# A change to a kernel

A Trainium2 kernel in Tile. Each change is traced through the code before it is run; then its result is given, and at the end why.

## The inputs

From the reference program:

~~~python
D_MODEL = 1024
BATCH = 1
SEQ = 256
DEPTH = 1
A_HEADS = 8
A_HEAD_DIM = 64
IDX_HEADS = 8
IDX_DIM = 64
TOPK_MAX = 256
B_HEADS = 8
Q_LORA = 384
KV_LORA = 256
QK_NOPE = 64
QK_ROPE = 32
V_DIM = 64
ROPE_THETA = 10000.0
Q_BLOCK = 128
N_EXPERTS = 32
TOP_K = 4
D_FF = 1024
SWIGLU_LIMIT = 7.0
SWIGLU_ALPHA = 1.702
DN_ALPHA = (2 * DEPTH) ** 0.25
DN_BETA = (8 * DEPTH) ** -0.25
LN_EPS = 1e-5
RMS_EPS = 1e-6
A_WIDTH = A_HEADS * A_HEAD_DIM
B_WIDTH = B_HEADS * V_DIM
SPLITS = (A_WIDTH, A_WIDTH, A_WIDTH, IDX_HEADS * IDX_DIM, IDX_DIM, IDX_HEADS,
          Q_LORA, KV_LORA, QK_ROPE, 2 * D_MODEL)
D_IN = sum(SPLITS)
kernel_name = "hybrid_dsa_mla_gated_moe_deepnorm"
_drawn_inputs = setup_inputs
def setup_inputs(seed: int = 0) -> dict:
    key = jax.random.key(seed)
    ks = jax.random.split(key, 24)
    f32 = jnp.float32
    L = DEPTH
    def nrm(k, shape, scale):
        return jax.random.normal(k, shape, f32) * scale
    x = nrm(ks[0], (BATCH, SEQ, D_MODEL), 1.0)
    start = jax.random.randint(ks[1], (BATCH, 1), 0, 4096, dtype=jnp.int32)
    positions = start + jnp.arange(SEQ, dtype=jnp.int32)[None, :]
    return {
        "x": x,
        "positions": positions,
        "w_in": nrm(ks[2], (L, D_MODEL, D_IN), D_MODEL ** -0.5),
        "b_gate": nrm(ks[3], (L, 2 * D_MODEL), 0.1),
        "rms_cq": 1.0 + nrm(ks[4], (L, Q_LORA), 0.01),
        "rms_ckv": 1.0 + nrm(ks[5], (L, KV_LORA), 0.01),
        "w_uq": nrm(ks[6], (L, Q_LORA, B_HEADS * (QK_NOPE + QK_ROPE)), Q_LORA ** -0.5),
        "w_ukv": nrm(ks[7], (L, KV_LORA, B_HEADS * (QK_NOPE + V_DIM)), KV_LORA ** -0.5),
        "w_o_a": nrm(ks[8], (L, A_WIDTH, D_MODEL), A_WIDTH ** -0.5),
        "w_o_b": nrm(ks[9], (L, B_WIDTH, D_MODEL), B_WIDTH ** -0.5),
        "w_out": nrm(ks[10], (L, D_MODEL, D_MODEL), D_MODEL ** -0.5 * DN_BETA),
        "ln1_g": 1.0 + nrm(ks[11], (L, D_MODEL), 0.01),
        "ln1_b": nrm(ks[12], (L, D_MODEL), 0.01),
        "w_router": nrm(ks[13], (L, D_MODEL, N_EXPERTS), D_MODEL ** -0.5),
        "b_router": nrm(ks[14], (L, N_EXPERTS), 0.01),
        "w_up": nrm(ks[15], (L, N_EXPERTS, D_MODEL, 2 * D_FF), D_MODEL ** -0.5),
        "b_up": nrm(ks[16], (L, N_EXPERTS, 2 * D_FF), 0.01),
        "w_down": nrm(ks[17], (L, N_EXPERTS, D_FF, D_MODEL), D_FF ** -0.5 * DN_BETA),
        "b_down": nrm(ks[18], (L, N_EXPERTS, D_MODEL), 0.01),
        "ln2_g": 1.0 + nrm(ks[19], (L, D_MODEL), 0.01),
        "ln2_b": nrm(ks[20], (L, D_MODEL), 0.01),
    }
def setup_inputs(seed=0):
    import zlib
    import numpy as np
    out = dict(_drawn_inputs(seed))
    spreads = {}
    factors = {'b_gate': 4.568,
     'rms_cq': 8.0,
     'rms_ckv': 8.0,
     'ln1_b': 2.691,
     'b_router': 3.155,
     'b_up': 8.0,
     'b_down': 8.0,
     'ln2_g': 5.675,
     'ln2_b': 5.898}
    for name, (base, spread) in spreads.items():
        noise = np.random.default_rng([zlib.crc32(name.encode()), seed]).standard_normal(out[name].shape)
        drawn = base * np.exp(spread * noise) if base else spread * noise
        out[name] = __import__('jax').numpy.asarray(drawn.astype(out[name].dtype))
    for name, factor in factors.items():
        out[name] = (out[name] * factor).astype(out[name].dtype)
    return out
~~~

## The kernel

This version passes the check below. Parts that the changes do not touch are left out, as marked.

~~~python
import math
from contextlib import ExitStack, nullcontext
import concourse.bass as bass
import concourse.tile as tile
from concourse import mybir
from concourse.bass import ds
from concourse.masks import make_identity
from concourse._compat import with_exitstack
F32 = mybir.dt.float32
F32R = mybir.dt.float32r
BF16 = mybir.dt.bfloat16
EN = mybir.EngineType
I32 = mybir.dt.int32
AF = mybir.ActivationFunctionType
OP = mybir.AluOpType
AX = mybir.AxisListType
PSUM = bass.MemoryType.PSUM
P = 128
D = 1024
T = 256
NT = T // P
KD = D // P
AH, AD = 8, 64
NSEL = 64
BH, QL, KVL, NOPE, ROPE, VD = 8, 384, 256, 64, 32, 64
NE, TOPK, FF = 32, 4, 1024
CAP = 64
# ... lines 28 to 40 left out
HALF_PI = math.pi / 2
ORDER = """
k0 tab ki qi00 qi01 kr qi10 lat0 lat1 qi11 lat2 uq00 lat3 ix00 lat4 ix10 norms uq01 ix01 causal kn kb0 vb0
uq10 ix11 kb1 sb01 sb00 vb1 qa10 uq11 sb10 tb00 qa00 qa11 ka00 tb01 ka10 tb10 tk0 mb0 tk1 ka01 qa01 mb1 ka11
sb11 tb11 mb2 va mb3 g20 sa00 g00 sa01 sa10 ta00 ta10 ta01 sa11 ta11 g01 ma0 ma1 g21 g70 g71 g40 ma2 ma3 g41
g50 g51 g10 g60 g11 | g30 g61 g31
"""
POOL = "1 4 5 10 14 15 17 18 19 21 22 29 36 38 40 41 43"
FLIP = 1
@with_exitstack
def decoder_layer(ctx: ExitStack, tc: tile.TileContext, A, dbg=None):
    nc = tc.nc
    te, ve, se, ge, sy = nc.tensor, nc.vector, nc.scalar, nc.gpsimd, nc.sync
    cst = ctx.enter_context(tc.tile_pool(name="cst", bufs=1))
    ring1 = ctx.enter_context(tc.tile_pool(name="ring1", bufs=NR1))
    ps4 = ctx.enter_context(tc.tile_pool(name="ps4", bufs=2, space=PSUM))
    ps2 = ctx.enter_context(tc.tile_pool(name="ps2", bufs=2, space=PSUM))
    ps1 = ctx.enter_context(tc.tile_pool(name="ps1", bufs=2, space=PSUM))
    def pair():
        return ps4.tile([P, 2, 512], F32, name="pair")
    def bank():
        return ps2.tile([P, 512], F32, name="bank")
# ... lines 63 to 74 stand in the diff
    def dump(name, ap):
        if dbg is not None and name in dbg:
            sy.dma_start(dbg[name], ap)
    pre = tc.alloc_tile_pool(name="pre", bufs=1)
    src = tc.alloc_tile_pool(name="src", bufs=1)
    work = tc.alloc_tile_pool(name="work", bufs=2)
    att = tc.alloc_tile_pool(name="att", bufs=1)
    soon = tc.alloc_tile_pool(name="soon", bufs=1)
    xt = slot().rearrange("p (k t) -> p k t", k=KD)
    w0 = slot()
    sy.dma_start(w0[:, :D], A["w_pre"][0][:, :D])
    for i in range(4):
        sy.dma_start(xt[:, 2 * i:2 * i + 2], A["xT"][:, 2 * i:2 * i + 2])
    sy.dma_start(w0[:, D:], A["w_pre"][0][:, D:])
    tmp1 = att.tile([P, 4, T], F32, name="tmp1", tag="v", bufs=2)
    tmp2 = att.tile([P, 4, T], F32, name="tmp2", tag="v", bufs=2)
    pos_i = tmp1[:, 0].bitcast(I32)
    cc = cst.tile([P, 5], F32, name="cc")
    sy.dma_start(cc, A["consts"])
    sy.dma_start(pos_i, A["positions"].to_broadcast([P, T]))
    vecs = cst.tile([21, P], F32, name="vecs")
    sy.dma_start(vecs[0:16], A["b_gate"].rearrange("(a p) -> a p", p=P))
    sy.dma_start(vecs[16:19], A["rms_cq"].rearrange("(a p) -> a p", p=P))
    sy.dma_start(vecs[19:21], A["rms_ckv"].rearrange("(a p) -> a p", p=P))
    def load(i, k, n=2048):
        if i == 0:
            t = w0
        else:
            t = slot()
            sy.dma_start(t[:, :n], A["w_pre"][i][:, :n])
        return t[:, :n].rearrange("p (k c) -> p k c", k=k)
    xh = src.tile([P, KD, T], F32R, name="xh")
    xl = src.tile([P, KD, T], F32R, name="xl")
    flip, spare, aside = [0], [], [int(i) for i in POOL.split()]
    def part(w, a, k, to=None):
# ... lines 110 to 116 left out
        se.copy(hi, w[:, a])
        (ge if flip[0] in aside else ve).tensor_sub(lo, w[:, a], hi.bitcast(F32))
        return [t.rearrange("p (k c) -> p k c", k=k) for t in (hi, lo)]
    def split(src, hi, lo):
        se.copy(hi, src)
        ve.tensor_sub(lo, src, hi.bitcast(F32))
    def mm3(out, lhs, rhs, start, stop):
        te.matmul(out, lhs[0], rhs[0], start=start, stop=False)
        te.matmul(out, lhs[0], rhs[1], start=False, stop=False)
        te.matmul(out, lhs[1], rhs[0], start=False, stop=stop)
    def mm8(out, lhs, rhs, n=KD):
        for k in range(n):
            te.matmul(out, lhs(k), rhs(k), start=(k == 0), stop=(k == n - 1))
    ident = cst.tile([P, P], F32, name="ident")
    make_identity(nc, ident)
# ... lines 132 to 143 left out
    se.activation(warm, mhalf[:, 0:1], AF.Sin)
# ... lines 145 to 148 left out
    idle = misc()
    for _ in range(20):
        te.matmul(idle[:, :P], ones, ones, start=True, stop=True)
    vecT = cst.tile([P, 21], F32, name="vecT")
    pv = misc()
    te.transpose(pv[:, :21], vecs, ident[:21, :21])
    ve.tensor_copy(vecT, pv[:, :21])
    def xproj(out, w):
        for k in range(KD):
            mm3(out, (w[0][:, k], w[1][:, k]), (xh[:, k], xl[:, k]), k == 0, k == KD - 1)
# ... lines 159 to 169 left out
    np_all = (slice(0, P), slice(0, 2))
    def rot():
        return soon.tile([P, 2, T], F32, name="rot", bufs=5)
    def rows_of(r):
        return slice(64 * (r % 2), 64 * (r % 2) + 64)
    def scores(b, S, q, k):
        big = pair().rearrange("p a (r t) -> p r a t", t=T)
# ... lines 177 to 195 left out
    held = {}
    def half_proj(i, a):
        if a == 0:
            held[i] = bank().rearrange("p (a t) -> p a t", a=2), load(i, 2)
        ps, w = held[i]
        xproj(ps[:, a], part(w, a, KD))
        return ps
    def keys_first():
        for a in range(2):
            ps = half_proj(0, a)
        se.copy(kr_in, ps[:, 1:2])
        held["ki"] = ps
    def rotary_tables():
# ... lines 209 to 211 left out
        ve.tensor_scalar(ang[:, 0], pos, cc[:, 0:1], None, op0=OP.mult)
        ve.tensor_scalar(ang[:, 1], pos, cc[:, 1:2], None, op0=OP.mult)
        rn = tmp2[:, 0:2]
        ve.tensor_scalar(rn, ang, 1.0 / (2 * math.pi), MAGIC, op0=OP.mult, op1=OP.add)
        ve.tensor_scalar(rn, rn, MAGIC, None, op0=OP.subtract)
        for c in (C1, C2, C3):
            ve.scalar_tensor_tensor(ang, rn, -c, ang, op0=OP.mult, op1=OP.add)
        rc = tmp2[:, 2:4]
        ve.tensor_scalar(rn, ang, HALF_PI, -2 * math.pi, op0=OP.is_gt, op1=OP.mult)
        ve.scalar_tensor_tensor(rc, ang, HALF_PI, rn, op0=OP.add, op1=OP.add)
        for i, (src, j) in enumerate(((rc, 0), (ang, 0), (rc, 1), (ang, 1))):
            d = tr_[:, i] if i < 2 else trb[:, i - 2, 0]
            ve.tensor_scalar(d, src[:, j], PI_IN, -PI_IN, op0=OP.min, op1=OP.max)
            se.activation(d, d, AF.Sin)
            if i % 2:
                ve.tensor_scalar(d, d, cc[:, 2:3], None, op0=OP.mult)
    def indexer_key():
        rope(held["ki"][:, 0:1], 1, tab_a(1), [(kim, (slice(0, P), slice(0, 1)))])
    def rope_key():
        kr = work.tile([P, T], F32, name="kr", tag="sq")
        rope(kr_in, 1, [trb[:, i, 0:1] for i in range(2)],
             [(kr[:, None, :], (slice(0, P), slice(0, 1)))])
        for c in range(2):
            hs = slice(64 - 64 * c, 96 - 64 * c)
            se.copy(kbv[hs, :, c], kr[hs, None, :].to_broadcast([32, 4, T]))
        wiT = work.tile([64, T], F32, name="wiT", tag="sq")
        ve.tensor_scalar(wiT[32:40], kr_in[32:40, 0], 8 ** -0.5, None, op0=OP.mult)
        pt = misc()
        for b in range(NT):
            te.transpose(pt[:, 8 * b:8 * b + 8], wiT[32:40, b * P:(b + 1) * P], ident[32:40, 32:40])
# ... lines 242 to 260 left out
    def index_scores(b, g):
# ... lines 262 to 267 left out
        se.activation(rel[:, :, :S].rearrange("p (r a) t -> p r a t", a=2), bg[:, :, :, :S], AF.Relu,
                      scale=AD ** -0.5)
        for r in range(4):
            hd = 4 * g + r
            if hd == 0:
                ve.tensor_scalar(sc[:, :S], rel[:, r, :S], wi[:, b, 0:1], None, op0=OP.mult)
            else:
                ve.scalar_tensor_tensor(sc[:, :S], rel[:, r, :S], wi[:, b, hd:hd + 1], sc[:, :S],
                                        op0=OP.mult, op1=OP.add)
    def selection(b):
# ... lines 278 to 281 left out
        for _ in range(NSEL // 8):
# ... lines 283 to 285 left out
        ve.tensor_scalar(mbias[b], sc[:, :S], -2.9e38, -BIG, op0=OP.is_gt, op1=OP.mult)
# ... lines 287 to 293 left out
    def latent(i):
        if i == 0:
            held["ss"] = misc()
        if i % 2 == 0:
            held["lat"] = load(3 + i // 2, 2) if i < 4 else load(5, 1, 1024)
        ps = bank()
        xproj(ps[:, :T], part(held["lat"], i % 2, KD))
        sq = held["sq", i] = work.tile([P, T], F32, name="sq")
        se.activation(sq, ps[:, :T], AF.Square)
        g = vecT[:, 16 + i:17 + i]
        se.activation(ch[:, i], ps[:, :T], AF.Copy, scale=g)
        ve.scalar_tensor_tensor(cl[:, i], ps[:, :T], g, ch[:, i].bitcast(F32), op0=OP.mult, op1=OP.subtract)
        if i:
            square(i - 1)
    def latent_norms():
        square(4)
        ssv = held["ss"][:, :4].rearrange("p (b j) -> p b j", b=NT)
        for j, n in enumerate((QL, KVL)):
            ve.tensor_scalar(rs[:, :, j], ssv[:, :, j], 1.0 / n, RMS_EPS, op0=OP.mult, op1=OP.add)
        rsf = rs.rearrange("p b j -> p (b j)")
        rsqrt(rsf, rsf)
        ve.tensor_scalar(qsc[:, :, 0], rs[:, :, 0], (NOPE + ROPE) ** -0.5, None, op0=OP.mult)
        ve.tensor_scalar(qsc[:, :, 1], rs[:, :, 0], -((NOPE + ROPE) ** -0.5), None, op0=OP.mult)
        dg = held["dg"] = soon.tile([P, NT, P], F32, name="dg")
        for b in range(NT):
            ve.tensor_scalar(dg[:, b], ident, rs[:, b, 1:2], None, op0=OP.mult)
    def key_norms():
        pk = misc()
        te.matmul(pk[:, :T], ones, held["dg"].rearrange("p b t -> p (b t)"), start=True, stop=True)
        se.copy(rsk, pk[:, :T])
    def query_b(g, i):
# ... lines 325 to 327 left out
        ps = bank().rearrange("p (a t) -> p a t", a=2)
# ... lines 329 to 333 left out
    def key_b(g):
# ... lines 335 to 337 left out
        ps = bank().rearrange("p (a t) -> p a t", a=2)
# ... lines 339 to 342 left out
        for a in range(2):
            for c in range(2):
                hs = slice(64 * c, 64 * c + 64)
                ve.tensor_mul(kbm[hs, 4 * g + 2 * a + c], ps[hs, a], rsk[hs])
    def value_b(b):
        if b == 0:
            held["vb"] = att.tile([P, NT, 512], F32, name="vb", tag="v", bufs=2)
        ps = bank()
        bs = slice(b * P, (b + 1) * P)
        for j in range(2):
            mm3(ps, (ch[:, 3 + j, bs], cl[:, 3 + j, bs]), [t[:, 0, 512:] for t in held["wk"][j]], j == 0, j == 1)
        se.activation(held["vb"][:, b, :], ps, AF.Copy, scale=rs[:, b, 1:2])
    def values_a():
        held["va"] = va = att.tile([P, NT, 512], F32, name="va", tag="v", bufs=2)
        pv = [bank() for _ in range(NT)]
# ... lines 358 to 368 left out
    def softmax(name, b, q, k, bias, scale):
# ... lines 370 to 372 left out
        st = work.tile([P, 4, 4], F32, name="st")
# ... lines 374 to 391 left out
    def turned(br, g, b):
# ... lines 393 to 396 left out
        for c in range(b + 1):
# ... lines 398 to 400 left out
            dst = p0[:, 4 * g:4 * g + 4, b * P:(b + 1) * P] if c == 0 else p1[:, 4 * g:4 * g + 4, :]
# ... lines 402 to 450 left out
    per = ctx.enter_context(tc.tile_pool(name="per", bufs=1, reuse_waits="tile", side="right"))
    moe = ctx.enter_context(tc.tile_pool(name="moe", bufs=1, reuse_waits="tile", side="right"))
    ring2 = ctx.enter_context(tc.tile_pool(name="ring2", bufs=NR2, reuse_waits="tile", side="right"))
    ringx = ctx.enter_context(tc.tile_pool(name="ringx", bufs=NRX, reuse_waits="tile", side="right"))
# ... lines 455 to 457 left out
    spare.append(pieces(per.tile([P, 2, 1024], F32R, name="sh", tag="h")))
# ... lines 459 to 467 left out
    def bias_parts(name, g, out):
        rows = A["b_" + name].rearrange("e (c n) -> (e c) n", n=512)
        raw = per.tile([96, 512], F32, name="braw")
        for i in range(3):
            sy.dma_start(raw[32 * i:32 * i + 32], rows[32 * g:32 * g + 32])
        if name == "up":
# ... lines 474 to 483 left out
    bdn = per.tile([96, 2, 512], BF16, name="bdown")
    def next_bup(g):
        bup[g] = per.tile([96, 512], BF16, name="bup", bufs=2)
        bias_parts("up", g, bup[g])
    lnp = per.tile([96, P], BF16, name="lnp")
    pick = per.tile([96, 32], BF16, name="pick")
    for i in range(3):
        ve.tensor_copy(pick[32 * i:32 * i + 32], ident[32 * i:32 * i + 32, 32 * i:32 * i + 32])
    spare.append(pieces(moe.tile([P, 2, 1024], F32R, name="sy", tag="y")))
    spare.append(pieces(per.tile([P, 2, 1024], F32R, name="sacc", tag="acc")))
    def router_tables():
        pt = misc()
        te.transpose(pt[:, :32], lnv[:32], ident[:32, :32])
        lnT = per.tile([P, 32], F32, name="lnT")
        ve.tensor_copy(lnT, pt[:, :32])
        ge.tensor_scalar(lnv, lnv, cc[:96, 4:5], None, op0=OP.mult)
        three_parts(lnv, lnp)
        wg = per.tile([P, KD, NE], F32, name="wg")
        ge.tensor_mul(wg, wr, lnT[:, 0:8, None].to_broadcast([P, KD, NE]))
        ge.tensor_mul(wr, wr, lnT[:, 8:16, None].to_broadcast([P, KD, NE]))
# ... lines 504 to 506 left out
        pt = misc()
# ... lines 508 to 511 left out
        ve.tensor_scalar(rt[:, 0], pt[:, :NE], -1.0, None, op0=OP.mult)
        ve.tensor_copy(rt[:, 1], pt[:, NE:2 * NE])
        return wg, rt, lnT
    def half(c):
        return slice(512 * c, 512 * c + 512)
    uo = [pair() for _ in range(NT)]
    def w_out(j, b, w):
        bs = slice(b * P, (b + 1) * P)
        for c in range(2):
            mm3(uo[b][:, c], (mixed_h[j % 2][:, bs], mixed_l[j % 2][:, bs]), (w[0][:, 0, half(c)], w[1][:, 0, half(c)]),
                j == 0, j == KD - 1)
    for name in later:
        steps[name]()
    src.release()
    ring4 = ctx.enter_context(tc.tile_pool(name="ring4", bufs=NR4, reuse_waits="tile", side="right"))
# ... lines 527 to 530 left out
    for j in range(KD):
        if j % 2 == 0:
            wo = load(15 + 3 * (j // 2), 2)
        ps = misc().rearrange("p (a t) -> p a t", a=2)
        w = part(wo, j % 2, KD)
# ... lines 536 to 548 left out
        if j == 3:
            xr = ringx.tile([P, NT, D], F32, name="xr", tag="x")
            for b in range(NT):
                sy.dma_start(xr[:, b, :], A["x"][b * P:(b + 1) * P, :])
        m = [moe.tile([P, T], F32R, name="m" + n, tag="pm" if n == "h" else "pgT", bufs=2) for n in "hl"]
# ... lines 554 to 557 left out
        if j in (3, 4):
            bias_parts("down", j - 3, bdn[:, j - 3])
    w = part(wu, 1, 1)
    pre.release()
    ring3 = ctx.enter_context(tc.tile_pool(name="ring3", bufs=NR3, reuse_waits="tile"))
    def bn(src, b, c):
        if c == 0:
            stats[b] = moe.tile([P, 2, 6], F32, name="bs", bufs=2)
        ve.bn_stats(out=stats[b][:, c], in_=src)
    def moments(b):
        mv = moe.tile([P, 2], F32, name="mv", bufs=2)
        ve.bn_aggr(out=mv, in_=stats[b])
        rstd = moe.tile([P, 1], F32, name="rstd", bufs=2)
        ve.tensor_scalar(rstd, mv[:, 1:2], LN_EPS, None, op0=OP.add)
        rsqrt(rstd, rstd)
        return mv[:, 0:1], rstd
    def center(dst, src, c, mean, gb):
        ve.scalar_tensor_tensor(dst, src, mean, gb(0, c), op0=OP.subtract, op1=OP.mult)
    def scale(dst, c, rstd, gb):
        ve.scalar_tensor_tensor(dst, dst, rstd, gb(1, c), op0=OP.mult, op1=OP.add)
    def shift_of(mean, rstd):
        shift = moe.tile([P, 1], F32, name="shift", bufs=2)
        ge.tensor_mul(shift, mean, rstd)
        ge.tensor_scalar(shift, shift, -1.0, None, op0=OP.mult)
        return shift
    def scale_shift_aside(dst, c, gb):
        ge.tensor_mul(dst, dst, gb(0, c))
        ge.tensor_add(dst, dst, gb(1, c))
    stats = [None] * NT
    h = per.tile([P, NT, D], F32, name="h")
    lgp = [misc()[:, :NE] for _ in range(NT)]
    uT = moe.tile([P, KD, T], F32, name="uT", tag="y")
# ... lines 590 to 593 left out
    def residual(ps, b, c):
        ve.scalar_tensor_tensor(h[:, b, half(c)], xr[:, b, half(c)], ALPHA, ps, op0=OP.mult, op1=OP.add)
    def transpose_u(b, c):
        pt = bank().rearrange("p (k t) -> p k t", k=4)
        for k in range(4):
            te.transpose(pt[:, k, :], h[:, b, (4 * c + k) * P:(4 * c + k + 1) * P], ident)
        se.copy(uT[:, 4 * c:4 * c + 4, b * P:(b + 1) * P], pt)
    def logits(b, c):
        for k in range(4 * c, 4 * c + 4):
            te.matmul(lgp[b], uT[:, k, b * P:(b + 1) * P], wg[:, k, :], start=(k == 0), stop=(k == KD - 1))
    def choose(b, mean, rstd):
        ve.scalar_tensor_tensor(lg[:, b, :NE], rt[:, 0], mean, lgp[b], op0=OP.mult, op1=OP.add)
        ve.scalar_tensor_tensor(lg[:, b, :NE], lg[:, b, :NE], rstd, rt[:, 1], op0=OP.mult, op1=OP.add)
        m8 = per.tile([P, 8], F32, name="m8", bufs=2)
        ve.max(out=m8, in_=lg[:, b])
        rep = moe.tile([P, NE + 4], F32, name="rep", bufs=2)
        ve.match_replace(out=rep, in_to_replace=m8, in_values=lg[:, b], imm_value=NEG)
        ve.tensor_scalar(msk[:, b], rep[:, :NE], -2.9e38, None, op0=OP.is_lt)
        return m8
    def gates_of(b, m8):
        sm = moe.tile([P, 4], F32, name="sm", bufs=2)
        ve.tensor_scalar(sm[:, 0:1], m8[:, 4:5], -1.0, None, op0=OP.mult)
        se.activation(gate[:, b], lg[:, b, :NE], AF.Exp, bias=sm[:, 0:1])
        ve.tensor_tensor_reduce(out=gate[:, b], in0=gate[:, b], in1=msk[:, b], scale=1.0, scalar=0.0,
                                op0=OP.mult, op1=OP.add, accum_out=sm[:, 1:2])
        ve.reciprocal(sm[:, 2:3], sm[:, 1:2])
        ve.tensor_scalar(gate[:, b], gate[:, b], sm[:, 2:3], None, op0=OP.mult)
    def select(e0):
        pm = moe.tile([P, NT, 2, CAP], F32, name="pm", bufs=2)
        for b in range(NT):
            ve.tensor_tensor(out=pm[:, b], in0=iota1[:, None, :CAP].to_broadcast([P, 2, CAP]),
                             in1=slot1[:, b, e0:e0 + 2, None].to_broadcast([P, 2, CAP]), op=OP.is_equal)
        return pm
    def shift_scale(dst, src, k, act):
        if act:
            se.activation(dst, src, AF.Identity, bias=lnT[:, 8 + k:9 + k], scale=lnT[:, k:k + 1])
        else:
            ve.tensor_scalar(dst, src, lnT[:, k:k + 1], lnT[:, 8 + k:9 + k], op0=OP.mult, op1=OP.add)
    def gather(pm, kk, some=(0, 4)):
        pt = misc().rearrange("p (k s) -> p k s", k=4)
        for k4 in range(*some):
            k = 4 * kk + k4
            for b in range(NT):
                te.matmul(pt[:, k4], h[:, b, k * P:(k + 1) * P], pm[:, b].rearrange("p e s -> p (e s)"),
                          start=(b == 0), stop=(b == NT - 1))
        return pt
    def gathered(pt, kk, act):
        xg = moe.tile([P, 4, P], F32, name="xg", bufs=2)
        for k4 in range(4):
            shift_scale(xg[:, k4], pt[:, k4], 4 * kk + k4, act(k4))
        return xg
    def put_bias(out, rows, n, stride):
        for i in range(2):
            m = n + stride * i
            te.matmul(out[64 * i:64 * i + 64], pick[:, m:m + 1].to_broadcast([96, CAP]), rows, start=True, stop=False)
    def bias_up(ea, up):
        for c in range(4):
            put_bias(up[c % 2][:, c // 2], bup[ea // 8], 4 * (ea % 8) + c, 4)
            yield
    slot1 = per.tile([P, NT, NE], F32, name="slot1")
    nblk_i = per.tile([P, NE + 1], I32, name="nblk_i")
    def count_blocks():
        pc = bank()[:, :NE]
# ... lines 657 to 664 left out
        ve.reduce_max(out=nblk[:, NE:NE + 1], in_=nblk[:, :NE], axis=AX.X)
        ve.tensor_copy(nblk_i, nblk)
    with tc.manual_schedule(engines={EN.PE, EN.DVE, EN.Activation}):
        hb = lambda b, c: h[:, b, half(c)]
        w_out(KD - 1, 0, w)
        for c in range(2):
            residual(uo[0][:, c], 0, c)
        w_out(KD - 1, 1, w)
# ... lines 673 to 676 left out
        for c in range(2):
            bn(hb(0, c), 0, c)
        st = [moments(0)]
# ... lines 680 to 682 left out
        for c in range(2):
            bn(hb(1, c), 1, c)
        st.append(moments(1))
# ... lines 686 to 688 left out
        top = [choose(0, *st[0])]
        shift = shift_of(*st[0])
        for c in range(2):
            se.activation(hb(0, c), hb(0, c), AF.Identity, bias=shift, scale=st[0][1])
            ve.tensor_scalar(hb(1, c), hb(1, c), st[1][0], st[1][1], op0=OP.subtract, op1=OP.mult)
        top.append(choose(1, *st[1]))
        up0 = [pair(), pair()]
        pr = bank()
        te.matmul(pr[:, 0:NE], tri[:, 0], msk[:, 0], start=True, stop=True)
        te.matmul(pr[:, NE:2 * NE], tri[:, 1], msk[:, 0], start=True, stop=False)
        for _ in bias_up(0, up0):
            pass
        te.matmul(pr[:, NE:2 * NE], tri[:, 0], msk[:, 1], start=False, stop=True)
        keep = bank()
        for _ in range(5):
            te.matmul(keep[:, :P], ones, ones, start=True, stop=True)
        ve.scalar_tensor_tensor(slot1, pr[:, :2 * NE].rearrange("p (b e) -> p b e", b=NT), 1.0, msk,
                                op0=OP.add, op1=OP.mult)
        pm0 = select(0)
        for b in range(NT):
            gates_of(b, top[b])
        xg0 = moe.tile([P, 4, P], F32, name="xg", bufs=2)
        firsts = [gather(pm0, 0, (2 * i, 2 * i + 2)) for i in range(2)]
        for k4 in range(4):
            shift_scale(xg0[:, k4], firsts[k4 // 2][:, k4], k4, k4 % 2 == 0)
    dump("gate", gate)
    dump("slot1", slot1)
    acc = per.tile([P, NT, D], F32, name="acc")
    order = seq[turn[0] % len(seq):] + seq[:turn[0] % len(seq)]
    turn[0] = 0
    seq[:] = [ring4] * NR4 + order + [ringx] + [ring3] * NR3 + [ringx]
    def add_rows(b, c, ps):
        ve.tensor_add(acc[:, b, half(c)], acc[:, b, half(c)], ps)
    def sigmoid(up, c, y):
        se.activation(y[:, 1, half(c)], up[c][:, 0], AF.Sigmoid, scale=SW)
    def swiglu(up, c, y):
        li, sg = y[:, 0, half(c)], y[:, 1, half(c)]
        ve.tensor_scalar(li, up[c][:, 1], LIMIT + 1.0, 1.0 - LIMIT, op0=OP.min, op1=OP.max)
        ve.scalar_tensor_tensor(sg, up[c][:, 0], LIMIT, sg, op0=OP.min, op1=OP.mult)
        ve.scalar_tensor_tensor(li, sg, LIMIT / (1.0 + math.exp(-SW * LIMIT)), li, op0=OP.min, op1=OP.mult)
    def transpose_y(y, q, room):
        aT = y[:, 1].rearrange("p (j s) -> p j s", j=8)
        yv = y[:, 0].rearrange("s (a p i) -> s a i p", a=4, i=2)
        pt = room.rearrange("p (j s) -> p j s", j=4)
        for j in range(4):
            jj = 4 * q + j
            te.transpose(pt[:, j], yv[:, jj // 2, jj % 2, :], ident)
        se.copy(aT[:, 4 * q:4 * q + 4], pt)
        return aT
    def up_view(e):
        return A["w_up"][e].rearrange("(k p) f -> p k f", p=P)
    def down_view(e):
        return A["w_down"][e].rearrange("(a p i) f -> p a (i f)", p=P, i=2)
    def spread(v, c, ps, last=True):
        for a in range(4):
            j = 8 * v + 4 * c + a
            te.matmul(ps[:, a * P:(a + 1) * P], pick[:, j:j + 1].to_broadcast([96, P]), lnp,
                      start=(a == 0), stop=(last and a == 3))
        return ps
    def last_norm(at):
        for i in range(4):
            se.copy(at[:, i], spread(2 + i // 2, i % 2, misc()))
        return at
    def scaled_residual():
        for c in range(2):
            g = spread(0, c, misc())
            for b in range(NT):
                ve.scalar_tensor_tensor(acc[:, b, half(c)], h[:, b, half(c)], ALPHA, g, op0=OP.mult, op1=OP.mult)
    def fetch_up(e, k, t):
# ... lines 758 to 768 stand in the diff
    early = {(f, e, k): f(e, k, slot()) for f, e, k in ahead}
    early[fetch_up, 0, KD - 1] = fetch_up(0, KD - 1, acc.rearrange("p b d -> p (b d)"))
# ... lines 771 to 787 stand in the diff
        pt = bank()
        for b in range(NT):
            te.transpose(pt[:, P * b:P * b + P], pm[:, b].rearrange("p e s -> p (e s)"), ident)
        for b in range(NT):
            te.matmul(pt[:, 2 * P:2 * P + 2], pm[:, b].rearrange("p e s -> p (e s)"), gate[:, b, ea:ea + 2],
                      start=(b == 0), stop=(b == NT - 1))
        se.copy(pT, pt[:, :2 * P].rearrange("p (b t) -> p b t", b=NT))
        for i in range(2):
            ve.tensor_copy(gs[64 * i:64 * i + 64], pt[64 * i:64 * i + 64, 2 * P + i:2 * P + i + 1])
        return pT, gs
    def add_scattered(ea, b, pT, y):
        for c in range(2):
            pa = misc()
            if ea == 0:
                spread(1, c, pa, last=False)
            scatter(pa, b, c, pT, y, ea > 0)
            add_rows(b, c, pa)
    order = tc.manual_schedule(engines={EN.PE, EN.DVE, EN.Activation})
# ... lines 806 to 903 stand in the diff
                se.copy(acc[:, b, half(c)], total[b][c])
    def more(e, base):
        sl = moe.tile([P, NT], F32, name="sl")
        gt = moe.tile([P, NT], F32, name="gt")
        ve.tensor_copy(sl, slot1[:, :, ds(e, 1)].rearrange("p b o -> p (b o)"))
        ve.tensor_copy(gt, gate[:, :, ds(e, 1)].rearrange("p b o -> p (b o)"))
        bu = slot()[0:1, :]
        sy.dma_start(bu, A["b_up"][ds(e, 1), :])
        bd = slot()[0:1, :D]
        sy.dma_start(bd, A["b_down"][ds(e, 1), :])
        ve.tensor_scalar(sl, sl, float(base), None, op0=OP.subtract)
        ve.tensor_scalar(bu[:, D:], bu[:, D:], 1.0, None, op0=OP.add)
        pm, pg = [moe.tile([P, NT, P], F32, name=n, tag="pm", bufs=2) for n in ("pm", "pg")]
        for b in range(NT):
            ve.tensor_scalar(pm[:, b], iota1, sl[:, b:b + 1], None, op0=OP.is_equal)
            ve.tensor_scalar(pg[:, b], pm[:, b], gt[:, b:b + 1], None, op0=OP.mult)
        xgs = []
        for kk in range(KD // 4):
            xg = moe.tile([P, 4, P], F32, name="xg", bufs=2)
            xgs.append(xg)
            pt = misc().rearrange("p (k s) -> p k s", k=4)
            for k4 in range(4):
                k = 4 * kk + k4
                for b in range(NT):
                    te.matmul(pt[:, k4], h[:, b, k * P:(k + 1) * P], pm[:, b], start=(b == 0), stop=(b == NT - 1))
            for k4 in range(4):
                shift_scale(xg[:, k4], pt[:, k4], 4 * kk + k4, k4 % 2 == 0)
        pt = misc().rearrange("p (b t) -> p b t", b=4)
        for b in range(NT):
            te.transpose(pt[:, b], pg[:, b], ident)
        pgT = moe.tile([P, NT, P], F32, name="pgT", bufs=2)
        se.copy(pgT, pt[:, :NT])
        up = [pair(), pair()]
        for c in range(4):
            te.matmul(up[c % 2][:, c // 2], ones[0:1, :], bu[:, 512 * c:512 * c + 512], start=True, stop=False)
        for k in range(KD):
            t = slot()
            sy.dma_start(t, w_up_rows[ds(e * KD + k, 1)].rearrange("a p f -> p (a f)"))
            for c in range(4):
                te.matmul(up[c % 2][:, c // 2], xgs[k // 4][:, k % 4], t[:, 512 * c:512 * c + 512], start=False, stop=(k == KD - 1))
        y = moe.tile([P, 2, FF], F32, name="y")
        for c in range(2):
            sigmoid(up, c, y)
            swiglu(up, c, y)
        for q in range(2):
            aT = transpose_y(y, q, misc())
        dn = [bank(), bank()]
        for c in range(2):
            te.matmul(dn[c], ones[0:1, :], bd[:, 512 * c:512 * c + 512], start=True, stop=False)
        for a in range(4):
            t = slot()
            sy.dma_start(t, w_dn_rows[ds(e * 4 + a, 1)].rearrange("a p f -> p (a f)"))
            for j in range(2):
                for c in range(2):
                    te.matmul(dn[c], aT[:, 2 * a + j], t[:, D * j + 512 * c:D * j + 512 * c + 512],
                              start=False, stop=(a == 3 and j == 1))
        for c in range(2):
            se.copy(y[:, 0, 512 * c:512 * c + 512], dn[c])
        for b in range(NT):
            for c in range(2):
                pa = misc()
                te.matmul(pa, pgT[:, b, :], y[:, 0, 512 * c:512 * c + 512], start=True, stop=True)
                add_rows(b, c, pa)
    w_up_rows = A["w_up"].rearrange("e (k p) f -> (e k) p f", p=P)
    w_dn_rows = A["w_down"].rearrange("e (a p i) f -> (e a) p (i f)", p=P, i=2)
    most = nc.values_load(nblk_i[0:1, NE:NE + 1], min_val=0, max_val=T // CAP)
    with tc.If(most > 1):
        with tc.For_i(0, NE, 1) as e:
            blocks = nc.values_load(nblk_i[0:1, ds(e, 1)], min_val=0, max_val=T // CAP)
            with tc.If(blocks > 1):
                more(e, CAP)
            with tc.If(blocks > 3):
# ... lines 976 to 981 stand in the diff
def _pack(inputs):
    import numpy as np
    w_in, w_uq, w_ukv = (np.asarray(inputs[n])[0] for n in ("w_in", "w_uq", "w_ukv"))
    def rows(w):
        return w.reshape(w.shape[0] // P, P, -1).transpose(1, 0, 2)
    def flat(*parts):
        b = np.concatenate([a.reshape(P, -1) for a in parts], axis=1)
        out = np.zeros((P, 2048), b.dtype)
        out[:, :b.shape[1]] = b
        return out
    r = lambda a, n: list(range(a, a + n))
    wi, uq, ukv = rows(w_in), rows(w_uq), rows(w_ukv)
    oa, ob, out = (rows(np.asarray(inputs[n])[0]) for n in ("w_o_a", "w_o_b", "w_out"))
    mixed = [c for a in range(2) for half in range(2) for c in r(32 * half + 16 * a, 16)]
    def two(base, c):
        return wi[:, :, [base + 64 * h + d for h in (2 * c, 2 * c + 1) for d in mixed]]
    def pair(base, g):
        return flat(two(base, 2 * g), two(base, 2 * g + 1))
    w8 = np.zeros((P, KD, P), wi.dtype)
    w8[:, :, 32:40] = wi[:, :, OWI:OWI + 8]
    for i in (0, 64):
        w8[:, :, i:i + ROPE] = wi[:, :, OKR:OKR + ROPE]
    blocks = [flat(wi[:, :, 2 * [OKI + d for d in mixed]], w8)]
    blocks += [pair(OQI, g) for g in range(2)]
    lat = [wi[:, :, OCQ + P * i:OCQ + P * i + P] for i in range(5)]
    blocks += [flat(*lat[2 * i:2 * i + 2]) for i in range(3)]
    ub = np.zeros((P, 3, 8, P), wi.dtype)
# ... lines 1009 to 1013 left out
    blocks.append(flat(ukv[:, :, [c for h in range(8) for c in r(128 * h, 64)]
                           + [c for h in range(8) for c in r(128 * h + 64, 64)]]))
    for g in range(2):
        blocks += [pair(OQA, g), pair(OKA, g)]
    blocks += [flat(wi[:, 4 * i:4 * i + 4, OVA:OVA + 512]) for i in range(2)]
    for m in range(4):
        blocks.append(flat(*(w[:, :, P * j:P * j + P] for j in (2 * m, 2 * m + 1) for w in (oa, ob))))
        blocks += [flat(*(wi[:, :, OG + D * a + P * j:OG + D * a + P * j + P] for a in range(2)))
# ... lines 1022 to 1024 left out
def _layout(inputs):
# ... lines 1026 to 1032 left out
    arrays["xT"] = np.ascontiguousarray(arrays["x"].T.reshape(KD, P, T).transpose(1, 0, 2))
# ... lines 1034 to 1043 left out
def kernel(**inputs):
# ... lines 1045 to 1048 left out
    A = {n: nc.dram_tensor(n, a.shape, mybir.dt.from_np(a.dtype), kind="ExternalInput").ap()
         for n, a in arrays.items()}
    A["out"] = nc.dram_tensor("out", (T, D), F32, kind="ExternalOutput").ap()
    with tile.TileContext(nc, schedule_with_timeline_sim=True) as tc:
        decoder_layer(tc, A)
    r = run_bass_kernel_spmd(nc, [arrays], core_ids=[0])
    return r.results[0]["out"].reshape(1, T, D)
~~~

## The check

Each version is built for the chip and then run in the instruction-level simulator with its race detector on. The run must end, and the outputs must be finite and agree with the reference within bounds. A version can fail by a data race, a semaphore race, a deadlock, NaN or inf, wrong values, a read of memory that it has not written, or a refusal by the build. The simulator fills memory that was never written with NaN and refuses most reads of bytes that still belong to an earlier tile. Tile gives a tile its slot at its first write; tiles of one tag take their slots in the order in which the code first writes them, while other ready work may be reordered; a deadlock over slots is found when the kernel is built.

## Change 1, to the kernel above

~~~diff
--- before.py
+++ after.py
@@ -63,12 +63,12 @@
     def misc():
         return ps1.tile([P, 512], F32, name="misc")
     turn, seq, once = [0], [ring1], []
-    def slot():
+    def slot(dtype=F32):
         if once:
             return once.pop()
         turn[0] += 1
         pool = seq[(turn[0] - 1) % len(seq)]
-        return pool.tile([P, 2048], F32, name="w", tag="x" if pool.name == "ringx" else "w")
+        return pool.tile([P, 2048], dtype, name="w", tag="x" if pool.name == "ringx" else "w")
     def rings(*pools):
         turn[0] = 0
         seq[:] = [p for p, n in pools for _ in range(n)]
@@ -758,11 +758,7 @@
         sy.dma_start(t, up_view(e)[:, k, :])
         return t
     def fetch_down(e, a, t):
-        cuts = 2 if e == NE - 1 and a == 3 else 1
-        for n in range(cuts):
-            v = slice(n * D // cuts, (n + 1) * D // cuts)
-            sy.dma_start(t.rearrange("p (j f) -> p j f", j=2)[:, :, v],
-                         down_view(e)[:, a, :].rearrange("p (j f) -> p j f", j=2)[:, :, v])
+        sy.dma_start(t, down_view(e)[:, a, :])
         return t
     ahead = [(fetch_up, i, k) for k in range(KD) for i in range(2)][:-2]
     ahead += [(fetch_down, i, a) for a in range(4) for i in range(2)][:NR1 + NR2 + NR3 + NR4 + NRX - len(ahead)]
@@ -771,17 +767,18 @@
     early[fetch_up, 1, KD - 1] = fetch_up(1, KD - 1, moe.tile([P, 2048], F32, name="wy", tag="y"))
     def fetch(f, e, k):
         return early.pop((f, e, k)) if (f, e, k) in early else f(e, k, slot())
+    def parts(y, dn, gs, c):
+        se.activation(y[:, 0, half(c)], dn[c], AF.Copy, scale=gs)
+        ve.scalar_tensor_tensor(y[:, 1, half(c)], dn[c], gs, y[:, 0, half(c)].bitcast(F32),
+                                op0=OP.mult, op1=OP.subtract)
     def parts_of(dn, gs):
         y = moe.tile([P, 2, FF], F32R, name="yp", tag="y")
         for c in range(2):
-            se.activation(y[:, 0, half(c)], dn[c], AF.Copy, scale=gs)
-        for c in range(2):
-            ve.scalar_tensor_tensor(y[:, 1, half(c)], dn[c], gs, y[:, 0, half(c)].bitcast(F32),
-                                    op0=OP.mult, op1=OP.subtract)
+            parts(y, dn, gs, c)
         return y
-    def scatter(out, b, c, pT, y, start):
+    def scatter(out, b, c, pT, y, start, stop=True):
         for a in range(2):
-            te.matmul(out, pT[:, b, :], y[:, a, half(c)], start=(start and a == 0), stop=(a == 1))
+            te.matmul(out, pT[:, b, :], y[:, a, half(c)], start=(start and a == 0), stop=(stop and a == 1))
     def slots_of(ea, pm):
         pT = moe.tile([P, NT, P], F32R, name="pgT", bufs=2)
         gs = moe.tile([P, 1], F32, name="gsl", bufs=2)
@@ -806,98 +803,159 @@
     with order:
         pm, up, xg = pm0, up0, [xg0, None]
         before = None
-        for ea in range(0, NE, 2):
-            last = ea == NE - 2
-            if last:
-                early.update({(f, e, k): f(e, k, slot()) for f, n in ((fetch_up, KD), (fetch_down, 4))
-                              for k in range(n) for e in (ea, ea + 1)})
-                gb2 = slot().rearrange("p (v n) -> p v n", v=4)
+        def up_products(up, ws, k):
+            for c in range(4):
+                for i in range(2):
+                    te.matmul(up[c % 2][64 * i:64 * i + 64, c // 2], xg[k // 4][:, k % 4, 64 * i:64 * i + 64],
+                              ws[i][:, 512 * c:512 * c + 512], start=False, stop=(k == KD - 1))
+        def down_products(dn, aT, ws, a, cs=(0, 1), js=(0, 1)):
+            for c in cs:
+                for j in js:
+                    for i in range(2):
+                        te.matmul(dn[c][64 * i:64 * i + 64, :], aT[:, 2 * a + j, 64 * i:64 * i + 64],
+                                  ws[i][:, D * j + 512 * c:D * j + 512 * c + 512], start=False, stop=(a == 3 and j == 1))
+        def bias_down(ea, dn, c):
+            put_bias(dn[c], bdn[:, ea // 16], 2 * (ea % 16) + c, 2)
+        for ea in range(0, NE - 4, 2):
             for k in range(KD):
                 if ea == 0 and k == 2:
                     xg[1] = gathered(gather(pm, 1), 1, lambda k4: k4 % 2 == 0)
-                ws = [fetch(fetch_up, ea + i, k) for i in range(2)]
-                for c in range(4):
-                    for i in range(2):
-                        te.matmul(up[c % 2][64 * i:64 * i + 64, c // 2], xg[k // 4][:, k % 4, 64 * i:64 * i + 64],
-                                  ws[i][:, 512 * c:512 * c + 512], start=False, stop=(k == KD - 1))
+                up_products(up, [fetch(fetch_up, ea + i, k) for i in range(2)], k)
                 if ea == 0 and k == 4:
                     count_blocks()
                 if k in (1, 2) and before:
                     add_scattered(ea - 2, k - 1, *before)
-                if k == 3 and not last:
+                if k == 3:
                     next_pm = select(ea + 2)
                 if k == 4:
                     pT, gs = slots_of(ea, pm)
-                if k == 3 and last:
-                    last_norm(gb2)
-                if k == 5 and last:
-                    total = [[misc() for _ in range(2)], [bank() for _ in range(2)]]
-                    for b in range(NT):
-                        for c in range(2):
-                            te.matmul(total[b][c], ident, acc[:, b, half(c)], start=True, stop=False)
             if ea % 8 == 2 and ea < NE - 8:
                 next_bup(ea // 8 + 1)
             y = moe.tile([P, 2, FF], F32, name="y")
             for c in range(2):
                 sigmoid(up, c, y)
             swiglu(up, 0, y)
-            if last:
-                free = [pair() for _ in range(2)]
-                dn, room = [t[:, 1] for t in free], [t[:, 0] for t in free]
-            else:
-                next_a = gather(next_pm, 0)
-                dn, room = [bank(), bank()], [misc(), None]
-            aT = transpose_y(y, 0, room[0])
-            if not last:
-                xg = [gathered(next_a, 0, lambda k4: True), None]
+            next_a = gather(next_pm, 0)
+            dn = [bank(), bank()]
+            aT = transpose_y(y, 0, misc())
+            xg = [gathered(next_a, 0, lambda k4: True), None]
             swiglu(up, 1, y)
             for c in range(2):
-                put_bias(dn[c], bdn[:, ea // 16], 2 * (ea % 16) + c, 2)
+                bias_down(ea, dn, c)
             for a in range(4):
-                ws = [fetch(fetch_down, ea + i, a) for i in range(2)]
-                for c in range(2):
-                    for j in range(2):
-                        for i in range(2):
-                            te.matmul(dn[c][64 * i:64 * i + 64, :], aT[:, 2 * a + j, 64 * i:64 * i + 64],
-                                      ws[i][:, D * j + 512 * c:D * j + 512 * c + 512],
-                                      start=False, stop=(a == 3 and j == 1))
+                down_products(dn, aT, [fetch(fetch_down, ea + i, a) for i in range(2)], a)
                 if a == 0:
-                    transpose_y(y, 1, room[1] if last else misc())
-                    if not last:
-                        xg[1] = gathered(gather(next_pm, 1), 1, lambda k4: False)
+                    transpose_y(y, 1, misc())
+                    xg[1] = gathered(gather(next_pm, 1), 1, lambda k4: False)
                     if ea == 0:
                         scaled_residual()
             y = parts_of(dn, gs)
             before = pT, y
-            if not last:
-                pm, up = next_pm, [pair(), pair()]
-                for _ in bias_up(ea + 2, up):
-                    pass
+            pm, up = next_pm, [pair(), pair()]
+            for _ in bias_up(ea + 2, up):
+                pass
+        ea, eb = NE - 4, NE - 2
+        wup = {(e, k): fetch_up(e, k, slot()) for p in (ea, eb) for k in range(KD) for e in (p, p + 1)}
+        wdn = {(e, a): fetch_down(e, a, slot()) for p in (ea, eb) for a in range(4) for e in (p, p + 1) if (p, a) != (eb, 3)}
+        for e in (eb, eb + 1):
+            wdn[e, 3] = slot()
+        for c, js in ((0, slice(0, 2)), (1, slice(0, 1)), (1, slice(1, 2))):
+            for e in (eb, eb + 1):
+                sy.dma_start(wdn[e, 3].rearrange("p (j f) -> p j f", j=2)[:, js, half(c)],
+                             down_view(e)[:, 3, :].rearrange("p (j f) -> p j f", j=2)[:, js, half(c)])
+        gb2 = slot().rearrange("p (v n) -> p v n", v=4)
+        yb = slot().rearrange("p (a n) -> p a n", a=2)
+        yp = slot(F32R).rearrange("p (a n) -> p a n", a=2)
+        ups = lambda p, k: [wup[p + i, k] for i in range(2)]
+        downs = lambda p, a: [wdn[p + i, a] for i in range(2)]
+        for k in range(KD):
+            up_products(up, ups(ea, k), k)
+            if k in (1, 2):
+                add_scattered(ea - 2, k - 1, *before)
+            if k == 3:
+                next_pm = select(eb)
+            if k == 4:
+                slots_a = slots_of(ea, pm)
+        y = moe.tile([P, 2, FF], F32, name="y")
+        for c in range(2):
+            sigmoid(up, c, y)
+        swiglu(up, 0, y)
+        next_a = gather(next_pm, 0)
+        aT = transpose_y(y, 0, misc())
+        xg = [gathered(next_a, 0, lambda k4: True), None]
+        swiglu(up, 1, y)
+        next_a = gather(next_pm, 1)
+        up = [pair(), pair()]
+        for _ in bias_up(eb, up):
+            pass
+        xg[1] = gathered(next_a, 1, lambda k4: False)
+        for k in range(KD):
+            up_products(up, ups(eb, k), k)
+            if k == 0:
+                transpose_y(y, 1, misc())
+            if k == 2:
+                last_norm(gb2)
+            if k == 4:
+                slots_b = slots_of(eb, next_pm)
+        for c in range(2):
+            sigmoid(up, c, yb)
+            swiglu(up, c, yb)
+        dn = [bank(), bank()]
+        for c in range(2):
+            bias_down(ea, dn, c)
+        down_products(dn, aT, downs(ea, 0), 0)
+        down_products(dn, aT, downs(ea, 1), 1)
+        aTb = transpose_y(yb, 0, misc())
+        transpose_y(yb, 1, misc())
+        down_products(dn, aT, downs(ea, 2), 2)
+        both = pair()
+        total = [[misc(), misc()], [both[:, c] for c in range(2)]]
+        for b in range(NT):
+            for c in range(2):
+                te.matmul(total[b][c], ident, acc[:, b, half(c)], start=True, stop=False)
+        down_products(dn, aT, downs(ea, 3), 3)
+        y = parts_of(dn, slots_a[1])
+        both = pair()
+        dn = [both[:, c] for c in range(2)]
+        for c in range(2):
+            bias_down(eb, dn, c)
+        for a in range(3):
+            down_products(dn, aTb, downs(eb, a), a)
+            if a == 0:
+                for b in range(NT):
+                    for c in range(2):
+                        scatter(total[b][c], b, c, slots_a[0], y, False, False)
+        pT, gs = slots_b
+        down_products(dn, aTb, downs(eb, 3), 3, (0,))
+        parts(yp, dn, gs, 0)
+        for j in range(2):
+            down_products(dn, aTb, downs(eb, 3), 3, (1,), (j,))
+        for b in range(NT):
+            scatter(total[b][0], b, 0, pT, yp, False)
+        bn(total[0][0], 0, 0)
+        parts(yp, dn, gs, 1)
+        bn(total[1][0], 1, 0)
+        for b in range(NT):
+            scatter(total[b][1], b, 1, pT, yp, False)
     def final(src, at):
         gb = lambda i, c: at[:, 2 * i + c]
         rows = slot().rearrange("p (b d) -> p b d", b=NT)
         dst = lambda b, c: rows[:, b, half(c)]
-        bn(src(0, 0), 0, 0)
-        bn(src(1, 0), 1, 0)
         bn(src(0, 1), 0, 1)
-        mean, rstd = moments(0)
-        center(dst(0, 0), src(0, 0), 0, mean, gb)
+        st = [moments(0)]
         bn(src(1, 1), 1, 1)
-        mean1, rstd1 = moments(1)
-        shift = shift_of(mean, rstd)
-        se.activation(dst(0, 1), src(0, 1), AF.Identity, bias=shift, scale=rstd)
+        shift = shift_of(*st[0])
+        se.activation(dst(0, 1), src(0, 1), AF.Identity, bias=shift, scale=st[0][1])
         scale_shift_aside(dst(0, 1), 1, gb)
-        scale(dst(0, 0), 0, rstd, gb)
-        for c in range(2):
-            center(dst(1, c), src(1, c), c, mean1, gb)
-            scale(dst(1, c), c, rstd1, gb)
-        for b in range(NT):
-            for c in range(2):
-                sy.dma_start(A["out"][b * P:(b + 1) * P, half(c)], dst(b, c))
+        st.append(moments(1))
+        center(dst(0, 0), src(0, 0), 0, st[0][0], gb)
+        scale(dst(0, 0), 0, st[0][1], gb)
+        for c in range(2):
+            center(dst(1, c), src(1, c), c, st[1][0], gb)
+            scale(dst(1, c), c, st[1][1], gb)
+        for b, c in ((0, 0), (1, 0), (0, 1), (1, 1)):
+            sy.dma_start(A["out"][b * P:(b + 1) * P, half(c)], dst(b, c))
     with tc.manual_schedule(engines={EN.PE, EN.DVE, EN.Activation}):
-        for c in range(2):
-            for b in range(NT):
-                scatter(total[b][c], b, c, pT, y, False)
         final(lambda b, c: total[b][c], gb2)
         for b in range(NT):
             for c in range(2):
@@ -976,6 +1034,8 @@
                 more(e, 3 * CAP)
     with tc.If(most > 1):
         at = slot().rearrange("p (v n) -> p v n", v=4)
+        for b in range(NT):
+            bn(acc[:, b, half(0)], b, 0)
         final(lambda b, c: acc[:, b, half(c)], last_norm(at))
 _INS = ["x", "positions", "b_gate", "rms_cq", "rms_ckv", "ln1_g", "ln1_b", "w_router", "b_router",
         "w_up", "b_up", "w_down", "b_down", "ln2_g", "ln2_b"]
~~~

### Trace

1. The diff, hunk by hunk.
 - `slot(dtype=F32)`: one ring tile `[P, 2048]`, 8 KiB per partition, now with a selectable dtype; tags "w" and "x".
 - `fetch_down`: one DMA, no cuts.
 - `parts(y, dn, gs, c)` is split out of `parts_of`; `scatter` gains `stop`.
 - `up_products`, `down_products` and `bias_down` are helpers over PSUM tiles `up` and `dn`.
 - The loop stops at `NE - 4`, so its last trip is ea = 26.
 - The tail prefetches the weights of experts 28 to 31 through `slot()`, then takes `gb2`, `yb`, `yp`. It interleaves both pairs and uses `misc`, `bank` and `pair` tiles for `total` and `dn`.
 - `final`: `bn` of half 0 moves to its callers; store order changes. The `If(most > 1)` branch gains two `bn` calls.

2. Loop body. With `last` gone, each trip keeps the non-last arm. On ea = 26, `next_pm = select(28)`, `before = pT, y`, and `up` gets biases for ea = 28 through `bias_up(28, up)`. `bup[28 // 8]` is `bup[3]`. `next_bup` is called at ea = 2, 10, 18, giving groups 1, 2, 3. Both tail pairs use group 3 (28 // 8 = 30 // 8 = 3), so the writer exists.

3. `slot(F32R)`: 2048 elements of 4 bytes, still 8 KiB. `yp` is written by `se.activation` and `scalar_tensor_tensor`, and read by a matmul beside the F32R `pT`, matching `parts_of`. Operand types close.

4. Does `scatter(..., False, False)` onto `total` accumulate on set bits? `te.matmul(total[b][c], ident, acc..., start=True, stop=False)` writes all 512 columns and 128 partitions of its own bank first. Each `total` is a separate bank: two `misc`, two halves of `both`. No other group opens there. The bits stay set, and the later start=False matmuls add.

5. PSUM tiles: `pair` has 2 slots (4 banks), `bank` 2, `misc` 2, 8 in all. In the tail, `up` for eb takes both pairs after both `swiglu` calls of ea. The first `both` needs one of them back, after `swiglu(up, c, yb)`, issued earlier. The second `both` takes the other. `dn` for ea takes the two banks. `total[0]` takes both `misc` slots after `transpose_y(yb, 1, misc())`, whose copy precedes it. No `misc` is asked for between that point and `final`. No cycle here.

6. Tag "y", one buffer: `before` is read by `add_scattered` at k = 1, 2, then `y` is written. `aT` is a view of `y[:, 1]`; its last reader is `down_products(dn, aT, downs(ea, 3), 3)`, issued before `parts_of` takes the next "y" tile. This holds. `yb` lives in the ring, so `aTb` does not compete for "y".

7. Ring tiles, numbered from the first tail `slot()` call.
 - `wup` for pair 28: 0 to 15, two per k.
 - `wup` for pair 30: 16 to 31; k uses 16 + 2k and 17 + 2k.
 - `wdn`: pair 28 takes 32 to 39; pair 30 with a = 0..2 takes 40 to 45; `wdn[e, 3]` takes 46 and 47.
 - `gb2` is 48, `yb` 49, `yp` 50.
 Every weight tile's writing DMA stands in the code ahead of the first write of `gb2`. So in its pool `gb2` gets its slot after all the weight tiles of that pool.

8. How many ring tiles L are there? The NR constants are left out, but each costs 8 KiB. The Trainium skill's SBUF page gives about 208 KiB usable per partition, so 26 × 8 = 208 is an upper limit before anything else. `h`, `acc` and `y` take 8 KiB each and are alive as well: (208 − 24) / 8 = 23. So L is at most 23, and smaller still after `xg`, `pm`, `pgT` and the biases.

 The printed `seq[:] = [ring4] * NR4 + order + [ringx] + [ring3] * NR3 + [ringx]` lists ring4 and ring3 once per buffer. The contents of `order` and the value of NRX are not printed; they are read as one entry per buffer too, so a pool's slot comes round after L turns.

9. Which tile must be released before `gb2` can be written? It is tile 48 − L, which with L ≤ 23 is tile 25 or later. Tile 25 is `wup[31, 4]`, read by `up_products(up, ups(eb, 4), 4)`. With L = 20 it is tile 28, read at k = 6.

10. When is `gb2` written? In the eb loop: `up_products(up, ups(eb, k), k)`, then `if k == 2: last_norm(gb2)`. By then PE has issued only the reads of tiles 16 to 21. A free slot at this point needs 48 − L ≤ 21, so L ≥ 27. That is 216 KiB, more than the whole usable partition. For comparison, the previous code fetched 24 tiles, gave `gb2` index 24 and wrote it after k = 3 (tiles 0 to 7 read), needing only L ≥ 17.

11. Can the write simply stall until PE reaches k = 4? `last_norm` runs `for i in range(4): se.copy(at[:, i], spread(2 + i // 2, i % 2, misc()))`.
 - `spread` 0 and 1 on PE fill the two `misc` slots, once `transpose_y(y, 1, misc())` from k = 0 has been copied out.
 - Copy 0 on Activation is the first write of `gb2` and waits for tile 48 − L.
 - `spread` 2 on PE needs a `misc` slot, released only by copy 0.
 - `up_products` for k = 3 and beyond, including the reader of tile 48 − L, stand behind `spread` 2 on PE.
 This block is under `order = tc.manual_schedule(engines={EN.PE, EN.DVE, EN.Activation})`, so PE, DVE and Activation keep code order and the later matmuls cannot move ahead. The cycle is copy 0 → tile 48 − L → PE k ≥ 4 → `spread` 2 → `misc` → copy 0.

12. Could `gb2` take another slot of its pool? Tiles 25 to 47 are 23 entries, at least one full turn of the ring. So the pool's last buffers' worth of tiles are all weights still unread after k = 2. They also come first in that tag's write order. No other slot opens.

13. Remaining places. `yb` (49) is first written after all eb `up_products`, so tiles up to 31 are free; 49 − L ≤ 31 needs L ≥ 18, plausible though not printed. `yp` (50) is written after the ea down products and clears more easily. In `final`, both callers have run `bn` for c = 0 on each b, so `stats[b]` has both halves before `moments`. In the `If`, `bn(acc...)` follows the copies of `total` into `acc`.

14. Weighing: the arithmetic of the split tail looks sound, but `last_norm(gb2)` is too early for a ring tile queued behind 48 weight tiles. The cycle does not depend on timing; it depends on L < 27, which capacity forces, and on manual order on PE and Activation. The residual doubt is the unprinted `order` list and the exact force of the manual schedule. The forecast is a deadlock over slots, found at build.

Verdict before the run: it deadlocks (chance of passing: 8 in 100).

### Result

The version deadlocked.

~~~text
DeadlockException: Deadlock detected!
Tile w_6241 (needed by I-6243, InstDMACopy from kernel.py::864) is waiting for a slot of tag 'w' (without tag= or offset=, a tile's tag is its name) of pool 'ring4' (bufs=2); all of that tag's slots are held by w_6201, w_6203.
Tile w_6249 (needed by I-6433, InstTensorCopy from kernel.py::750) is waiting for a slot of tag 'w' (without tag= or offset=, a tile's tag is its name) of pool 'ring2' (bufs=5); all of that tag's slots are held by w_6205, w_6207, w_6209, w_6225, w_6227.
Tile misc_6440 (needed by I-6441, InstMatmult from kernel.py::745) is waiting for a slot of tag 'misc' (without tag= or offset=, a tile's tag is its name) of pool 'ps1' (bufs=2); all of that tag's slots are held by misc_6428, misc_6434.
Tile w_6233 (needed by I-6234, InstDMACopy from kernel.py::761) is waiting for a slot of tag 'w' (without tag= or offset=, a tile's tag is its name) of pool 'ring3' (bufs=4); all of that tag's slots are held by w_6193, w_6195, w_6197, w_6231.
Tile w_6239 (needed by I-6240, InstDMACopy from kernel.py::761) is waiting for a slot of tag 'x' of pool 'ringx' (bufs=2); all of that tag's slots are held by w_6199, w_6229.
If the tiles on a line above must be live at the same time, raise bufs= for their tag or give some of them another tag.
  line 1112, in kernel: with tile.TileContext(nc, schedule_with_timeline_sim=True) as tc:
~~~

## Trying a fix

Steps 9 to 11 found it. `w_6249` is `gb2`, tile 48; L is 20, so in `ring2` it needs `w_6205`, tile 28. Line 750's copy waits for that, and `misc_6440` is the third `spread` waiting for `misc_6428`. A repair must place `last_norm` after tile 28's reader, at k = 6.

~~~diff
--- before.py
+++ after.py
@@ -894,5 +894,5 @@
             if k == 0:
                 transpose_y(y, 1, misc())
-            if k == 2:
+            if k == 6:
                 last_norm(gb2)
             if k == 4:
~~~

At k = 6 the readers of tiles 28 and 29 already stand on PE, so `gb2` gets a `ring2` slot and `spread` gets `misc` slots back. `yb` then needs tile 29 and `yp` tile 30, both read by k = 7; `rows` needs tile 31. The `pair`, `bank`, "y" and "pgT" counts also close. The patch adds no tile or byte. The remaining risk is a wrong value or race in the never-run tail, and left-out lines. Chance of passing: 87 in 100.

The patched version passed the check.

The patched version passed, which bears out that `gb2` waited for tile 28 and that no second fault the check can see lay behind it; it was not run on a chip. The patch cures the fault for the check, keeps the whole interleaved tail, and gives up only the early place of `last_norm`. "A repair must place `last_norm` after tile 28's reader" is too strong: drawing `gb2` earlier from the ring, where it falls in a pool that has a slot free for its first write at k = 2, would be another place to mend, untested.

## Why change 1 failed

The deciding rule is that a tile gets its slot at its first write, in code order within its tag, while PE and Activation keep code order under `tc.manual_schedule`. It comes from the stated Tile rules and the code. Before the change `gb2` was tile 24, written after k = 3. With a turn of 20 it needed tile 4, which the k = 2 products read, so that reader was already issued.

On a chip. The build stops while the instructions are being ordered, so no program exists and nothing reaches a chip.

The trace in hindsight. The forecast was right, by the real cause. Steps 7 and 9 to 11 decided it, and they hold. Recounted: 16 + 16 + 8 + 6 + 2 = 48 tiles stand before `gb2`, the reads issued reach tile 21, and L ≥ 27 would be needed, or 216 KiB. Step 8 rested on unprinted NR constants and the unprinted `order` list. The message prints the buffer counts of four of the pools (2, 5, 4 and 2) but not that of `ring1`. Its held tiles, 22 to 30 and 38 to 41, and its waiting tiles, 42, 45, 46 and 48, fit a turn of 20, as step 9 gave for L = 20. The patched version passed with the rest of the tail unchanged, so steps 5, 6 and 13 stand as free of a slot cycle.

To carry over. The first write may wait for those readers, but none of them may stand behind anything that waits for that write. Here the two-slot `misc` tag and the manual order on PE put the reader behind it.
